# A change to a kernel

A Trainium2 kernel in raw Bass. Each change is traced through the code before it is run; then its result is given, and at the end why.

## The inputs

From the reference program:

~~~python
D_MODEL = 1024
BATCH = 1
SEQ = 512
DEPTH = 2
MIX_WIDTH = D_MODEL
M_HEADS = 4
M_HEAD_DIM = (MIX_WIDTH // 2) // M_HEADS
M_WIDTH = M_HEADS * M_HEAD_DIM
A_HEADS = 8
A_HEAD_DIM = (MIX_WIDTH - M_WIDTH) // A_HEADS
A_WIDTH = A_HEADS * A_HEAD_DIM
D_FF = 4 * D_MODEL
CONV_WIDTH = 5
M_CHUNK = 64
DILATED_PATTERNS = ((128, 1), (512, 4), (2048, 16))
BAND_BLOCK = 64
ROPE_THETA = 10000.0
NORM_EPS = 1e-6
NEG_INF = -1e30
IN_SPLITS = (M_WIDTH, M_WIDTH, M_WIDTH, M_WIDTH, 2 * M_HEADS, 2 * M_HEADS, A_WIDTH, A_WIDTH, A_WIDTH)
IN_WIDTH = 4 * M_WIDTH + 4 * M_HEADS + 3 * A_WIDTH
DEPTH_2 = 1
CTX_LEN = 256
GRID_W = 64
N_MOD = 6
EPS = 1e-6
DA_HEADS = 8
DA_QK = 64
DA_V = 2 * DA_QK
DA_QK_COLS = DA_HEADS * 2 * DA_QK
DA_WIDTH = DA_HEADS * DA_V
ROPE_FREQS = DA_QK // 4
Q_BLOCK = 128
RW_HEADS = 16
RW_HEAD = 64
RW_WIDTH = RW_HEADS * RW_HEAD
RW_W_LORA = 64
RW_A_LORA = 64
RW_G_LORA = 128
RW_SHIFT_CH = 3 * RW_WIDTH + RW_W_LORA + RW_A_LORA + RW_G_LORA
L2_EPS = 1e-12
def setup_inputs(seed=0):
    out = dict(first_inputs(seed))
    for name, value in second_inputs(seed + 1).items():
        if name != "x":
            out[name + "_2"] = value
    return out
def setup_inputs(seed=0):
    import zlib
    import numpy as np
    out = dict(_drawn_inputs(seed))
    spreads = {}
    factors = {'gate_i_b': 8.0,
     'head_norm_g': 3.387,
     'b_mod_2': 3.077,
     'norm1_g_2': 3.926,
     'q_norm_g_2': 25.964,
     'k_norm_g_2': 25.741,
     'diff_out_g_2': 39.896,
     'rw_w_up_2': 5.708,
     'rw_a_up_2': 4.034,
     'rw_ln_g_2': 54.44,
     'rw_ln_b_2': 64.0,
     'norm2_g_2': 24.112,
     'diff_lambda_2': 3.581,
     'rw_a0_2': 2.791}
    for name, (base, spread) in spreads.items():
        noise = np.random.default_rng([zlib.crc32(name.encode()), seed]).standard_normal(out[name].shape)
        drawn = base * np.exp(spread * noise) if base else spread * noise
        out[name] = jnp.asarray(drawn.astype(out[name].dtype))
    for name, factor in factors.items():
        out[name] = (out[name] * factor).astype(out[name].dtype)
    return out
~~~

## The kernel

This version passes the check below. Parts that the changes do not touch are left out, as marked.

~~~python
from contextlib import ExitStack
import concourse.bass as bass
from concourse import mybir
F32 = mybir.dt.float32
F32R = mybir.dt.float32r
U32 = mybir.dt.uint32
I32 = mybir.dt.int32
ALU = mybir.AluOpType
ACT = mybir.ActivationFunctionType
AX = mybir.AxisListType
P = 128
D = 1024
DC = D // P
S = 512
ST = S // P
# ... lines 16 to 18 left out
BANKS = 8
# ... lines 20 to 41 left out
    def __init__(self, pairs, after, wait=None):
        super().__init__(pairs)
        self.after, self.wait = after, wait
# ... lines 45 to 47 left out
        self.wait = wait
class Share:
    def __init__(self, arena):
        self.arena, self.at = arena, 0
# ... lines 52 to 91 left out
    def after(self, ins):
        self.n += 1
        ins.then_inc(self.sem, 1)
        self.eng.wait_ge(self.sem, self.base + self.n)
# ... lines 96 to 119 left out
class NormLead(Side):
# ... lines 121 to 123 left out
        self.nc, self.T, self.x, self.xn, self.gain, self.hT = nc, T, x, xn, gain, hT
# ... lines 125 to 128 left out
    def lead_scalar(self, act, chain):
# ... lines 130 to 134 left out
        nc.scalar.activation(stats[:, 1, :], stats[:, 3, :], ACT.Sqrt).then_inc(self.root_taken, 1)
        act.wait_ge(self.inverse_ready, 1)
        nc.scalar.activation(xn[:, 3, :], x[:, 3, :], ACT.Copy, scale=stats[:, 2, 3:4]).then_inc(self.rows_scaled, 1)
    def lead_vector(self, dve, chain):
# ... lines 139 to 145 left out
        dve.wait_ge(self.root_taken, 1)
# ... lines 147 to 152 left out
        psum, ident = self.T["psum"], self.T["ident"]
# ... lines 154 to 167 left out
            self.nc.vector.scalar_tensor_tensor(self.hT.lo[:, c, :], self.T["psum"][:, c, :], self.gain(c),
                                                self.hT.hi[:, c, :].bitcast(F32), ALU.mult, ALU.subtract
                                                ).then_inc(self.operand_ready, 1)
# ... lines 171 to 173 left out
class MlpSide(NormLead):
    SLOTS, TILES = 2, 3 * DC
# ... lines 176 to 190 left out
    def load(self, act, m):
        if m >= self.SLOTS:
            act.wait_ge(self.mod_summed, self.sums_before(m - self.SLOTS + 1))
        self.nc.scalar.dma_start(self.slots[m % self.SLOTS], self.weights[m // DC, m % DC]
                                 ).then_inc(self.mod_loaded[m % self.SLOTS], 16)
    def scalar(self, act, chain, b, g):
# ... lines 197 to 204 left out
        if h == self.at(self.TILES - 1) + 1:
            act.wait_ge(self.mod_summed, self.sums_before(self.TILES))
# ... lines 207 to 209 left out
    def vector(self, dve, chain, b, g):
        h = ST * b + g
        for m in range(self.TILES):
            if self.at(m) == h:
                dve.wait_ge(self.mod_loaded[m % self.SLOTS], 16 * (m // self.SLOTS + 1))
# ... lines 215 to 220 left out
        before = self.sums_before(m) + which
# ... lines 222 to 226 left out
class ModulatedLead(NormLead):
# ... lines 228 to 231 left out
    def bind(self, landed, *sems):
        NormLead.bind(self, landed, *sems[:-1])
        self.whole_ready = sems[-1]
    def quarter_scalar(self, act, chain, q):
        for c in range(QC * q, QC * q + QC):
            act.wait_ge(self.whole_ready, c + 1)
            self.nc.scalar.copy(self.hT.hi[:, c, :], self.whole[:, c, :]).then_inc(self.hi_scaled, 1)
    def quarter_vector(self, dve, chain, q):
        nc, affine, whole = self.nc, self.affine, self.whole
        for c in range(QC * q, QC * q + QC):
            dve.wait_ge(self.transposed, c + 1)
            nc.vector.tensor_scalar(whole[:, c, :], self.T["psum"][:, c, :], affine[:, 0, c:c + 1],
                                    affine[:, 1, c:c + 1], ALU.mult, ALU.add).then_inc(self.whole_ready, 1)
# ... lines 245 to 248 left out
def gemm_phase(nc, psum, blocks, tail=None, raw_ring=RAW_RING, side=None, early=None, once=False):
    with ExitStack() as ctx:
# ... lines 251 to 264 left out
        for b, (src, groups) in enumerate(blocks):
            for g in groups(SplitBlock(ring, b)):
                g = tuple(g)
                bank, start, stop = g[5:8] if len(g) > 5 else (len(flat) % BANKS, True, True)
# ... lines 269 to 277 left out
        with Phase(nc, names + (side.names if side else [])) as (block, *sems):
# ... lines 279 to 337 left out
            def each(eng, which, split, chain, beside=None, ahead=None):
# ... lines 339 to 346 left out
                for b in range(len(blocks)):
                    groups = [i for i in range(len(flat)) if flat[i][0] == b]
                    for i in groups:
# ... lines 350 to 355 left out
                        _b, rows, cols, pairs, evac, e, bank = flat[i][:7]
                        if e == which and evac is not None:
# ... lines 358 to 363 left out
                            evac(chain, psum[0:rows, bank, 0:cols]).then_inc(emptied[e], 1)
# ... lines 365 to 408 left out
    psum, ident, x = T["psum"], T["ident"], T["x"]
    cols, stats = T["cols"], T["stats"]
    I = T["in"]
# ... lines 412 to 418 left out
    hT = sbuf_split(mixing, nc, "hT", [P, DC, S])
# ... lines 420 to 476 left out
        gemm_phase(nc, psum, blocks, raw_ring=2, side=side)
# ... lines 478 to 496 left out
        hT = sbuf_split(ctx, nc, "hT_mlp", [P, DC, S])
# ... lines 498 to 532 left out
        gemm_phase(nc, psum, blocks, tail=low_part, raw_ring=2,
                   side=MlpSide(nc, T, x, xn, gain(8), hT, I["w_mod"][l], T["cond_d"].to_broadcast([P, 2, D]),
                                T["cols_d"][l]))
# ... lines 536 to 667 left out
def mlstm_phase(nc, T, side, qkpad, v_ext, mo, y, aqk, qp):
    psum, ident = T["psum"], T["ident"]
    maskF, maskB, selneg = T["maskF"], T["maskB"], T["selneg"]
    SCALE = M_DIM ** -0.5
    with ExitStack() as ctx:
# ... lines 673 to 688 left out
        with Phase(nc, names) as (block, cols_transposed, cols_copied, scores_ready, maxima_ready, diagonal_ready,
# ... lines 690 to 700 left out
            def _(dve):
# ... lines 702 to 750 left out
                def gated(h):
                    dve.wait_ge(root_taken, h + 1)
# ... lines 753 to 774 left out
            def _(act):
# ... lines 776 to 791 left out
                def root(h):
# ... lines 793 to 797 left out
                    nc.scalar.activation(ss[:, h % 2, 1, :], ss[:, h % 2, 0, :], ACT.Sqrt, bias=eps[:],
                                         scale=1.0 / M_DIM).then_inc(root_taken, 1)
# ... lines 800 to 807 left out
            def _(pe):
# ... lines 809 to 815 left out
                def scores(h):
                    for j in range(ST):
                        if h:
                            pe.wait_ge(prod_ready, 8 * h - ST + j + 1)
                        nc.tensor.matmul(psum[:, j, :], qk[:, 4 + h, j * P:(j + 1) * P], qk[:, h, :],
                                         start=True, stop=True).then_inc(scores_ready, 1)
# ... lines 822 to 850 left out
def attention_phase(nc, T, aqk, av, qp, y, yT, weights):
    psum, ident, amask = T["psum"], T["ident"], T["amask"]
# ... lines 853 to 856 left out
    with ExitStack() as ctx:
# ... lines 858 to 866 left out
        with Phase(nc, names) as (block, y_turned, y_rounded, y_low, scores_ready, scores_masked,
# ... lines 868 to 886 left out
            def _(pe):
# ... lines 888 to 892 left out
                def scores(u):
                    h, i = divmod(u, ST)
                    if u >= 2:
                        pe.wait_ge(scores_masked, u - 1)
                    if h >= 2:
                        pe.wait_ge(q_padded, h - 1)
                    nc.tensor.matmul(psum[:, u % 2, :], qp[:, h % 2, i * P:(i + 1) * P], aqk[:, 4 + h // 2, :],
                                     start=True, stop=True).then_inc(scores_ready, 1)
# ... lines 901 to 964 left out
            def _(act):
# ... lines 966 to 971 left out
                def copy(u):
                    h, i = divmod(u, ST)
                    act.wait_ge(probs_turned, u + 1)
                    if h >= 2:
                        act.wait_ge(values_ready, h - 1)
                    nc.scalar.copy(pT[:, h % 2, :, i * P:(i + 1) * P],
                                   psum[:, 2 + u % 2, :].rearrange("p (k q) -> p k q", k=ST)
                                   ).then_inc(turned_copied, 1)
                def out_part(pair):
                    act.wait_ge(values_ready, 2 * pair + 2)
                    for mine, sums in halves(pair):
                        nc.scalar.copy(yT.hi[mine, MC + pair, :], sums).then_inc(out_rounded, 1)
                for v in range(UNITS + 7):
                    if v < UNITS:
                        probs(v)
                    if v < MC:
                        act.wait_ge(y_turned, v + 1)
                        nc.scalar.copy(yT.hi[:, v, :], psum[:, 8 - MC + v, :]).then_inc(y_rounded, 1)
# ... lines 990 to 1027 left out
PEER_HEADS, N_KEYS, TOPK = 8, 128, 16
SLOTS = PEER_HEADS * TOPK
RING = 6
def modulation_phase(nc, T, x, xn, sb):
    I, psum, affine, gate_rows, ident = T["in"], T["psum"], T["affine"], T["gate_rows"], T["ident"]
# ... lines 1033 to 1041 left out
    with Phase(nc, names) as (block, cols_loaded, fg_loaded, ctx_loaded, small_loaded, ones_set, squares_summed,
# ... lines 1043 to 1069 left out
        def _(act):
# ... lines 1071 to 1074 left out
            nc.scalar.activation(st[:, 1, :], st[:, 3, :], ACT.Sqrt).then_inc(root_taken, 1)
# ... lines 1076 to 1087 left out
        def _(dve):
            chain = Chain(dve, vec_step)
            def final_norm():
# ... lines 1091 to 1096 left out
                dve.wait_ge(root_taken, 1)
# ... lines 1098 to 1145 left out
class HeadNorm(Side):
# ... lines 1147 to 1185 left out
    def scalar(self, act, chain, b, g):
        if (b, g) in self.SQUARE_AT:
            self.square(act, self.SQUARE_AT[b, g])
        if (b, g) in self.FIRST_AT and self.FIRST_AT[b, g] < len(self.jobs):
            n = self.FIRST_AT[b, g]
            act.wait_ge(self.sums_ready, n + 1)
            self.nc.scalar.activation(self.ss[:, 2 + n % 2, :], self.ss[:, n % 2, :], ACT.Sqrt
                                      ).then_inc(self.root_taken, 1)
# ... lines 1194 to 1207 left out
    def scale(self, dve, chain, n):
# ... lines 1209 to 1211 left out
        inverse = self.ss[:, n % 2, :]
        dve.wait_ge(self.root_taken, n + 1)
        nc.vector.reciprocal(inverse, self.ss[:, 2 + n % 2, :]).then_inc(self.inverse_ready, 1)
# ... lines 1215 to 1235 left out
class ModulatedHeads(HeadNorm):
# ... lines 1237 to 1243 left out
        self.psum, self.affine, self.xn, self.whole, self.hT = T["psum"], T["affine"], xn, whole, hT
# ... lines 1245 to 1253 left out
    def gpsimd(self, pool):
# ... lines 1255 to 1259 left out
        for c in range(DC):
            pool.wait_ge(self.whole_ready, c + 1)
# ... lines 1262 to 1274 left out
    def quarter_scalar(self, act, chain, q):
        for c in range(QC * q, QC * q + QC):
            act.wait_ge(self.whole_ready, c + 1)
            self.nc.scalar.copy(self.hT.hi[:, c, CTX:], self.whole[:, c, CTX:]).then_inc(self.hi_scaled, 1)
    def quarter_vector(self, dve, chain, q):
        for c in range(QC * q, QC * q + QC):
            dve.wait_ge(self.transposed, c + 1)
            self.modulate(self.whole[:, c, CTX:], self.psum[:, c, :], 0, c).then_inc(self.whole_ready, 1)
# ... lines 1283 to 1298 left out
    def scalar(self, act, chain, b, g):
        HeadNorm.scalar(self, act, chain, b, g)
        if b == 0 and g in self.CTX_AT:
# ... lines 1302 to 1304 left out
            self.nc.scalar.copy(self.hT.hi[:, both, 0:CTX], self.whole[:, both, 0:CTX]).then_inc(self.ctx_high, 1)
# ... lines 1306 to 1337 left out
def diff_attention_phase(nc, T, qT, kT, v, neg, qp, oa, sq, gates_d, weights):
    psum, ident = T["psum"], T["ident"]
    SCALE = DA_QK ** -0.5
    UNITS = DA_HEADS * ST
    with ExitStack() as ctx:
# ... lines 1343 to 1353 left out
        with Phase(nc, names) as (block, scores0_ready, scores1_ready, max0_taken, max1_taken, probs0_ready,
# ... lines 1355 to 1373 left out
            def _(pool):
                for u in range(UNITS):
                    h, i = divmod(u, ST)
                    for m in range(2):
# ... lines 1378 to 1380 left out
                        nc.gpsimd.tensor_copy(qp[mine, u % 4, m, :], qT[mine, i, h, :]).then_inc(q_padded, 1)
            @block.tensor
            def _(pe):
                def scores(m):
                    def step(u):
                        h, i = divmod(u, ST)
                        if u >= 1:
                            pe.wait_ge(probs_ready[m], u)
                        pe.wait_ge(q_padded, 2 * u + m + 1)
                        for a, b in ((0, 512), (512, N_ALL)):
                            last = nc.tensor.matmul(S_of(m)[:, a:b], qp[:, u % 4, m, :], kT[:, a // P:b // P, h, :],
                                                    start=True, stop=True)
                        last.then_inc(scores_ready[m], 1)
                    return step
# ... lines 1395 to 1452 left out
            def _(act):
# ... lines 1454 to 1465 left out
                def copy(u):
                    act.wait_ge(turned_ready, u + 1)
                    if u >= 2:
                        act.wait_ge(values_ready, u - 1)
                    nc.scalar.copy(pT[:, u % 2, :], turned).then_inc(turned_copied, 1)
# ... lines 1471 to 1475 left out
class MixerSpill(Side):
    SLOTS = 4
# ... lines 1478 to 1487 left out
    def bind(self, landed, *sems):
        self.landed = landed
        self.slot_spilled = sems[:self.SLOTS]
        (self.heads_spilled, self.constants_loaded, self.zeroed, self.share_kept, self.mean_ready, self.root_taken, self.inverse_ready,
         self.rows_scaled) = sems[self.SLOTS:]
# ... lines 1493 to 1500 left out
    def lead_vector(self, dve, chain):
        nc, sq, og = self.nc, self.sq, self.og
        nc.vector.tensor_scalar(sq[:, 1, :], sq[:, 0, :], 1.0 / P, EPS, ALU.mult, ALU.add).then_inc(self.mean_ready, 1)
        dve.wait_ge(self.root_taken, 1)
        nc.vector.reciprocal(sq[:, 0, :], sq[:, 2, :]).then_inc(self.inverse_ready, 1)
        nc.vector.tensor_scalar(og[:], og[:], 1.0 - LAM_INIT, None, ALU.mult).then_inc(self.inverse_ready, 1)
    def lead_scalar(self, act, chain):
        act.wait_ge(self.mean_ready, 1)
        self.nc.scalar.activation(self.sq[:, 2, :], self.sq[:, 1, :], ACT.Sqrt).then_inc(self.root_taken, 1)
# ... lines 1510 to 1521 left out
    def slot_free(self, eng, n):
        if n >= self.SLOTS:
            eng.wait_ge(self.slot_spilled[n % self.SLOTS], 16 * (n // self.SLOTS))
    def gpsimd(self, pool):
# ... lines 1526 to 1530 left out
        for n, (b, g, to, width) in enumerate(self.tiles):
            self.landed(pool, b, g)
            nc.gpsimd.dma_start(to, self.slot(n)).then_inc(self.slot_spilled[n % self.SLOTS], 16)
# ... lines 1534 to 1538 left out
        for i in range(self.SLOTS):
            pool.wait_ge(self.slot_spilled[i], 16 * (len(self.tiles) // self.SLOTS))
# ... lines 1541 to 1561 left out
def rwkv_phase(nc, T, R, lora, gd, ob_d, weights):
    psum, ident, cst = T["psum"], T["ident"], R["cst"]
    I = T["in"]
# ... lines 1565 to 1568 left out
    orders = [list(range(NCH)), list(range(CCH - 1, -1, -1)) + list(range(NCH - 1, CCH - 1, -1))]
# ... lines 1570 to 1572 left out
    qr, wq, wb, wk, wV = R["qr"], R["wq"], R["wb"], R["wk"], R["wV"]
# ... lines 1574 to 1628 left out
    with Phase(nc, names) as (
# ... lines 1630 to 1877 left out
        def _(act):
            def solve(k, u):
                lv, step, b = solve_step(k)
                if k >= 3 and lv <= LEVELS and step == 0:
                    n = 15 * u + 3 * (lv - 1) + b + 1
                    act.wait_ge(u_ready, n)
                    nc.scalar.copy(flat4(U[:, batch(b)]), psum[:, b, :]).then_inc(u_copied, 1)
            def fill(k, u):
                b, which = divmod(k - 3, 3)
                if which == 1:
                    act.wait_ge(b_turned, 3 * u + b + 1)
                    nc.scalar.copy(flat4(wbt[:, u % 2, batch(b)]), psum[:, 3, :]).then_inc(bt_copied, 1)
                elif which == 2:
                    act.wait_ge(k_turned, 3 * u + b + 1)
                    nc.scalar.copy(flat4(wkt[:, u % 2, batch(b)]), psum[:, 3, :]).then_inc(kt_copied, 1)
            def scan(k, u):
                n, step = divmod(k, 3)
                c = orders[u % 2][n]
                if step == 0:
                    act.wait_ge(w_ready, 12 * u + n + 1)
                    nc.scalar.copy(wW[:], psum[:, 4, 0:P]).then_inc(w_copied, 1)
                elif step == 1:
                    act.wait_ge(n_ready, 12 * u + n + 1)
                    nc.scalar.copy(wN[:], psum[:, 4, P:2 * P]).then_inc(n_copied, 1)
# ... lines 1902 to 1906 left out
            def widen_q(half, u):
# ... lines 1908 to 1911 left out
                nc.scalar.copy(wq[at, u % 2, :, half, :], cells(qr[at, 0, 0:N_ALL])).then_inc(q_widened, 1)
# ... lines 1913 to 1939 left out
            def tile_copies(k, g):
# ... lines 1941 to 1945 left out
                nc.scalar.copy(wV[64:P, g % 2, batch(b), 1, :], turned[64:P, :, 1, :]).then_inc(v_copied, 1)
# ... lines 1947 to 1949 left out
                else:
                    nc.scalar.copy(wV[0:64, g % 2, 0:3, 0, :], turned[0:64, 1:4, 0, :]).then_inc(v_copied, 1)
                    nc.scalar.copy(wV[0:64, g % 2, NCH - 1, 0, :], turned[0:64, 0, 0, :]).then_inc(v_copied, 1)
# ... lines 1953 to 1995 left out
        def _(dve):
# ... lines 1997 to 2037 left out
            def fill(k, u):
                b, which = divmod(k - 3, 3)
# ... lines 2040 to 2052 left out
            def outputs(j, u):
# ... lines 2054 to 2056 left out
                at = slice(x0 * P, (x0 + 4) * P)
# ... lines 2058 to 2064 left out
            def prepare(k, u):
                g, d = divmod(u, 2)
# ... lines 2067 to 2072 left out
                elif k == 4:
                    dve.wait_ge(sums_ready, u + 1)
                    nc.vector.tensor_tensor(dec[:], Lc[:], dec[:], ALU.subtract).then_inc(less_ready, 1)
                elif k == 7:
# ... lines 2077 to 2079 left out
                elif k == 8:
                    nc.vector.tensor_scalar(aa[:], aa[:], prm[:, g, 5:6], prm[:, g, 9:10], ALU.mult, ALU.add
                                            ).then_inc(a_ready, 1)
                elif k == 9:
# ... lines 2084 to 2086 left out
                elif k == 12:
# ... lines 2088 to 2092 left out
                elif k == 13:
                    dve.wait_ge(exps_ready, 3 * u + 2)
                    nc.vector.tensor_tensor(qr[:, r_slot(u), CTX:N_ALL], zr[:], eR[:, CTX:], ALU.mult).then_inc(r_ready, 1)
                elif k in (20, 21):
                    h = k - 20
                    at = slice(64 * h, 64 * h + 64)
# ... lines 2099 to 2104 left out
                elif k in (23, 24):
                    h = k - 23
                    at = slice(64 * h, 64 * h + 64)
# ... lines 2108 to 2112 left out
                elif k == 22:
# ... lines 2114 to 2128 left out
            def norms(k, g):
# ... lines 2130 to 2132 left out
                elif k in NORM_AT:
# ... lines 2134 to 2136 left out
                elif k == 35:
                    dve.wait_ge(inverse_ready, 3 * g + 3)
                    nc.vector.tensor_tensor(kk[:], kr[:], nrm[:], ALU.mult).then_inc(kk_ready, 1)
            def finals(k, g):
# ... lines 2141 to 2143 left out
                elif k == 13:
# ... lines 2145 to 2148 left out
                elif k == 14:
                    dve.wait_ge(centred, g + 1)
                    nc.vector.tensor_tensor(sq[:], yb[:], yb[:], ALU.mult).then_inc(sq_ready, 1)
                elif k in (18, 20):
                    h = (k - 18) // 2
                    at = slice(256 * h, 256 * h + 256)
                    dve.wait_ge(ln_root, g + 1)
                    nc.vector.reciprocal(sq[:, at], sq[:, at]).then_inc(ln_inverse, 1)
                elif k == 21:
                    dve.wait_ge(ln_inverse, 2 * g + 2)
                    nc.vector.tensor_tensor(yb[:], yb[:], sq[:], ALU.mult).then_inc(normed, 1)
                elif k == 23:
# ... lines 2161 to 2163 left out
                elif k == 25:
                    dve.wait_ge(scaled, g + 1)
                    nc.vector.tensor_tensor(yb[:], yb[:], bonus[:, g % 2, :], ALU.add).then_inc(added, 1)
                elif k == 27:
# ... lines 2168 to 2193 left out
class MergeOperands(Side):
# ... lines 2195 to 2219 left out
    def high(self, act, n):
# ... lines 2221 to 2227 left out
        self.nc.scalar.copy(self.operands[(n // DC) % 2].hi[:, n % DC, :], self.source(n)).then_inc(self.hi_split, 1)
# ... lines 2229 to 2251 left out
def rwkv_constants():
# ... lines 2253 to 2270 left out
    out["reset"] = np.broadcast_to((tt % L_CH != 0).astype(f), (P, N_ALL)).copy()
# ... lines 2272 to 2288 left out
def peer_phases(nc, T, x, out):
    with ExitStack() as ctx:
# ... lines 2291 to 2293 left out
        sel = sb("sel_idx", [P, ST, SLOTS], I32)
        gate = sb("sel_gate", [P, ST, SLOTS])
        qT = sb("qT_p", [P, 2 * PEER_HEADS, S])
        hT = sb("hT_p", [P, DC, S])
        search = Search(nc, T, qT, sel, gate, sb)
        expert_phase(nc, T, x, h, hT, search, sel, gate, out, sb)
class Search:
    AHEAD = 4
    def __init__(self, nc, T, qT, sel, gate, sb):
        self.nc, self.psum, self.qT, self.sel, self.gate = nc, T["psum"], qT, sel, gate
        self.keys = sb("keys", [P, 2 * PEER_HEADS, N_KEYS])
        self.iota = sb("iota16", [P, TOPK])
        self.loads = [(self.keys[:], T["in"]["peer_keys"]), (self.iota[:], T["in"]["iota16"])]
        self.sc = sb("key_scores", [P, 2, N_KEYS])
        self.top = sb("top_val", [P, 2, TOPK])
        self.topi = sb("top_pos", [P, 2, TOPK], U32)
        self.topf = sb("top_posf", [P, 2, TOPK])
        self.cand = sb("cand", [P, TOPK * TOPK])
        self.best = sb("best", [P, 2, TOPK])
        self.besti = sb("best_pos", [P, TOPK], U32)
        self.hi = sb("pos_hi", [P, 2, TOPK], U32)
        self.hif = sb("pos_hif", [P, 2, TOPK])
# ... lines 2316 to 2331 stand in the diff
        nc = self.nc
        chain.after(nc.vector.max(v16[:, 0:8], vals))
        chain.after(nc.vector.max_index(i16[:, 0:8], v16[:, 0:8], vals))
        chain.after(nc.vector.match_replace(vals, v16[:, 0:8], vals, -3e38))
# ... lines 2336 to 2339 left out
    def top_of_head(self, chain, h):
        first = self.top[:, 0, :].rearrange("p (a o) -> p a o", o=1).to_broadcast([P, TOPK, TOPK])
        second = self.top[:, 1:2, :].to_broadcast([P, TOPK, TOPK])
        chain.after(self.nc.vector.tensor_tensor(self.cand[:].rearrange("p (a b) -> p a b", a=TOPK), first, second,
                                                 ALU.add))
        self.top16(chain, self.cand[:], self.best[:, h % 2, :], self.besti[:])
    def numbers(self, chain, h):
        nc, hi, hif, pick, found = self.nc, self.hi, self.hif, self.pick, self.found
        t, hd = divmod(h, PEER_HEADS)
# ... lines 2349 to 2352 left out
        for w in range(2):
            rank = hif[:, w, :].rearrange("p (k o) -> p k o", o=1).to_broadcast([P, TOPK, TOPK])
            io = self.iota[:].rearrange("p (o a) -> p o a", o=1).to_broadcast([P, TOPK, TOPK])
            chain.after(nc.vector.tensor_tensor(pick[:], rank, io, ALU.is_equal))
            places = self.topf[:, w, :].rearrange("p (o a) -> p o a", o=1).to_broadcast([P, TOPK, TOPK])
            chain.after(nc.vector.tensor_tensor(pick[:], pick[:], places, ALU.mult))
            chain.after(nc.vector.reduce_sum(found[:, w, :], pick[:], AX.X))
        chain.after(nc.vector.scalar_tensor_tensor(found[:, 0, :], found[:, 0, :], float(N_KEYS),
                                                   found[:, 1, :], ALU.mult, ALU.add))
        return nc.vector.tensor_copy(self.sel[:, t, hd * TOPK:(hd + 1) * TOPK], found[:, 0, :])
# ... lines 2363 to 2366 left out
    def gates(self, chain, h):
        nc, den, best = self.nc, self.den, self.best[:, h % 2, :]
        t, hd = divmod(h, PEER_HEADS)
        chain.after(nc.vector.reduce_sum(den[:, h % 2, 0:1], best, AX.X))
        chain.after(nc.vector.reciprocal(den[:, h % 2, 1:2], den[:, h % 2, 0:1]))
        return nc.vector.tensor_scalar(self.gate[:, t, hd * TOPK:(hd + 1) * TOPK], best, den[:, h % 2, 1:2], None,
                                       ALU.mult)
def expert_phase(nc, T, x, h, hT, search, sel, gate, out, sb):
    I, psum, ident, stats = T["in"], T["psum"], T["ident"], T["stats"]
    scale_of, shift_of = (T["affine"][:, 2, i, :] for i in range(2))
    qT, keys = search.qT, search.keys
    BATCH = 4
# ... lines 2379 to 2385 stand in the diff
    dots = sb("dots", [P, 2, BATCH])
    g1 = sb("g1", [P, 2, BATCH])
    g2 = sb("g2", [P, 2, BATCH])
    diag = sb("diag", [P, 2 * BATCH, P])
    wq = sb("wq", [P, WR, DC, P])
    warm = sb("warm", [P, 1])
    UN = ST * SLOTS
    HEADS = ST * PEER_HEADS
    BPH = TOPK // BATCH
    LATER = slice(P, S)
    with Phase(nc, [f"row_landed{i}" for i in range(RB)] + [f"wq_landed{i}" for i in range(WR)] +
               ["keys_landed", "warm_set", "warmed", "first_squared", "squared", "mean_ready", "root_taken", "inverse_ready",
                "first_scaled", "row_scaled", "row_turned", "whole_ready", "back_turned", "h_ready", "wq_used", "query_ready",
                "query_taken", "later_ready", "later_taken",
                "dot_taken", "inner_ready", "tanh_ready", "weights_ready", "diag_ready", "row_used", "tile_ready",
                "tile_taken", "out_written", "scores_ready", "scores_copied", "shifted", "exps_ready", "chosen",
                "gate_ready", "vec_step"]) as (block, *sems):
        row_landed, wq_landed = sems[:RB], sems[RB:RB + WR]
        (keys_landed, warm_set, warmed, first_squared, squared, mean_ready, root_taken, inverse_ready,
         first_scaled, row_scaled, row_turned, whole_ready, back_turned, h_ready, wq_used, query_ready, query_taken, later_ready,
# ... lines 2406 to 2411 stand in the diff
            return psum[:, pair(t) + c // 4, (c % 4) * P:(c % 4 + 1) * P]
# ... lines 2413 to 2419 stand in the diff
                if n >= WR:
                    sp.wait_ge(wq_used, n - WR + 1)
                sp.dma_start(wq[:, n % WR], I["peer_wq"][n % TILES]).then_inc(wq_landed[n % WR], 16)
            weight(0)
# ... lines 2424 to 2430 stand in the diff
                sp.dma_start(out[:, t, :], x[:, t, :]).then_inc(out_written, 16)
            sp.wait_ge(out_written, 16 * ST)
        @block.gpsimd
        def _(pool):
            nc.gpsimd.memset(warm[:], 1.0).then_inc(warm_set, 1)
            for n in range(UN):
                t, s = divmod(n, SLOTS)
                if s % TOPK == 0:
                    pool.wait_ge(chosen, n // TOPK + 1)
# ... lines 2440 to 2445 left out
        def _(dve):
# ... lines 2447 to 2450 left out
            def inverse(a, b):
                nc.vector.reciprocal(stats[:, 2, a:b], stats[:, 1, a:b]).then_inc(inverse_ready, 1)
            def first_tile():
# ... lines 2454 to 2457 left out
                dve.wait_ge(root_taken, 1)
                inverse(0, 1)
                dve.wait_ge(inverse_ready, 1)
                nc.vector.tensor_scalar(h[:, 0, :], x[:, 0, :], stats[:, 2, 0:1], None, ALU.mult
                                        ).then_inc(first_scaled, 1)
                dve.wait_ge(row_turned, 1)
                for c in range(DC // 2):
                    nc.vector.tensor_scalar(hT[:, c, 0:P], chunk(0, c), scale_of[:, c:c + 1], shift_of[:, c:c + 1],
# ... lines 2466 to 2471 stand in the diff
                    dve.wait_ge(h_ready, 2 * t + 2)
                dve.wait_ge(row_landed[n % RB], 16 * (n // RB + 1))
                if n >= 1:
                    dve.wait_ge(dot_taken, n)
                if s % BATCH == 0 and n >= 2 * BATCH:
                    dve.wait_ge(weights_ready, n // BATCH - 1)
                nc.vector.scalar_tensor_tensor(prod[:], rows[:, n % RB, 0:D], 1.0, h[:, t, :], ALU.mult, ALU.mult,
                                               accum_out=dots[:, (n // BATCH) % 2, s % BATCH:s % BATCH + 1]
                                               ).then_inc(dot_taken, 1)
            def gelu(b):
                zz, u1, u2 = dots[:, b % 2, :], g1[:, b % 2, :], g2[:, b % 2, :]
                t, s = divmod(b * BATCH, SLOTS)
                dve.wait_ge(dot_taken, (b + 1) * BATCH)
# ... lines 2485 to 2487 left out
                chain.after(nc.vector.scalar_tensor_tensor(u2, zz, 0.5, gate[:, t, s:s + BATCH], ALU.mult, ALU.mult))
                dve.wait_ge(tanh_ready, b + 1)
                if b >= 2:
                    dve.wait_ge(diag_ready, (b - 1) * BATCH)
                nc.vector.scalar_tensor_tensor(u2, u1, 1.0, u2, ALU.add, ALU.mult).then_inc(weights_ready, 1)
            def search_step(hd, k):
                if k == 0:
                    dve.wait_ge(scores_ready, hd + 1)
                    search.copy_scores(hd).then_inc(scores_copied, 1)
                    dve.wait_ge(scores_copied, hd + 1)
                if k < 2:
                    search.top_of_set(chain, k)
                elif k == 2:
                    search.top_of_head(chain, hd)
                else:
                    search.shift(chain, hd).then_inc(shifted, 1)
                    search.numbers(chain, hd).then_inc(chosen, 1)
            def open_gates(hd):
                dve.wait_ge(exps_ready, hd + 1)
                search.gates(chain, hd).then_inc(gate_ready, 1)
                dve.wait_ge(gate_ready, hd + 1)
            def take(t):
                dve.wait_ge(tile_ready, t + 1)
                acc = psum[:, 2 * (t % 2):2 * (t % 2) + 2, :].rearrange("p b n -> p (b n)")
                chain.after(nc.vector.tensor_tensor(xt[:], acc, T["gate_rows"][:, 1, :], ALU.mult))
                nc.vector.tensor_tensor(x[:, t, :], x[:, t, :], xt[:], ALU.add).then_inc(tile_taken, 1)
                dve.wait_ge(tile_taken, t + 1)
# ... lines 2515 to 2523 stand in the diff
            for b in range(ST * NBT):
                for i in range(BATCH):
                    dot(b * BATCH + i)
                gelu(b)
                nxt = b // BPH + 2
                if b % BPH == 0 and nxt <= HEADS:
                    open_gates(nxt - 1)
                if nxt < HEADS:
# ... lines 2532 to 2536 left out
        def _(act):
            def whole(t, c):
                nc.scalar.activation(hT[:, c, own(t)], chunk(t, c), ACT.Identity, bias=shift_of[:, c:c + 1],
                                     scale=scale_of[:, c:c + 1]).then_inc(whole_ready, 1)
# ... lines 2541 to 2544 left out
            def scaled_row(t):
                if t == 1:
                    act.wait_ge(inverse_ready, 2)
                nc.scalar.activation(h[:, t, :], x[:, t, :], ACT.Copy, scale=stats[:, 2, t:t + 1]
                                     ).then_inc(row_scaled, 1)
            def take_query(j):
                act.wait_ge(query_ready, j + 1)
                nc.scalar.copy(qT[:, j, 0:P], psum[:, 2 + j % 2, 0:P]).then_inc(query_taken, 1)
            def take_back(t):
                for half in range(2):
# ... lines 2555 to 2563 stand in the diff
            act.wait_ge(warm_set, 1)
            nc.scalar.activation(warm[:], warm[:], ACT.Sqrt).then_inc(warmed, 1)
            nc.scalar.activation(h[:, 1, :], x[:, 1, :], ACT.Square, accum_out=stats[:, 0, 1:2]).then_inc(squared, 1)
            act.wait_ge(mean_ready, 1)
            nc.scalar.activation(stats[:, 1, 0:1], stats[:, 3, 0:1], ACT.Sqrt).then_inc(root_taken, 1)
            for t in range(2, ST):
                nc.scalar.activation(h[:, t, :], x[:, t, :], ACT.Square, accum_out=stats[:, 0, t:t + 1]
                                     ).then_inc(squared, 1)
            act.wait_ge(row_turned, 1)
            for c in range(DC // 2, DC):
# ... lines 2574 to 2602 stand in the diff
                                     ).then_inc(tanh_ready, 1)
                act.wait_ge(weights_ready, b + 1)
                for i in range(BATCH):
                    n = b * BATCH + i
                    if n >= 2 * BATCH:
# ... lines 2608 to 2616 stand in the diff
        @block.tensor
        def _(pe):
            def turn_row(t):
                if t == 0:
                    pe.wait_ge(first_scaled, 1)
                else:
                    pe.wait_ge(row_scaled, t)
                if t == 2:
                    pe.wait_ge(h_ready, 2)
                if t == 3:
                    pe.wait_ge(whole_ready, 2 * DC)
                for c in range(DC):
# ... lines 2629 to 2680 stand in the diff
            query(1)
            scores(0)
            query(2)
# ... lines 2684 to 2717 stand in the diff
                    pe.wait_ge(tile_taken, t - 1)
                for half in range(2):
                    last = nc.tensor.matmul(psum[:, 2 * (t % 2) + half, :], diag[:, n % (2 * BATCH), :],
                                            rows[:, n % RB, D + half * NB:D + (half + 1) * NB],
                                            start=(s == 0), stop=(s == SLOTS - 1))
                last.then_inc(row_used, 1)
                if s == SLOTS - 1:
                    pe.wait_ge(row_used, n + 1)
                    pe.sem_inc(tile_ready, 1)
def second_block_program(nc, T, out):
    I, psum, ident, x = T["in"], T["psum"], T["ident"], T["x"]
# ... lines 2729 to 2743 left out
    with ExitStack() as stage:
# ... lines 2745 to 2752 left out
        hT = sbuf_split(stage, nc, "hT_all", [P, DC, N_ALL])
# ... lines 2754 to 2756 left out
        def rows_of(dst, half, first_tile, tiles):
            def groups(w):
                res = []
                for t in range(tiles):
                    o = dst[:, t, half * NB:(half + 1) * NB]
                    ev = (lambda ch, acc, o=o: nc.vector.tensor_copy(o, acc)) if t % 2 == 0 else \
                        (lambda ch, acc, o=o: nc.scalar.copy(o, acc))
# ... lines 2764 to 2768 left out
        with ExitStack() as att:
# ... lines 2770 to 2786 left out
            def with_turns(groups, order):
                def both(w):
                    g = groups(w)
                    res = []
                    for item in order:
                        if item < AT:
                            res.append(g[item])
                        else:
                            n = item - AT
                            res += [(P, NB, heads.turns(n, half), lambda ch, acc, n=n, half=half: nc.scalar.copy(
# ... lines 2797 to 2807 left out
            qT = q[:].rearrange("p t (h s) -> p t h s", s=P)
# ... lines 2809 to 2812 left out
            diff_attention_phase(nc, T, qT, kT, v, lora[:, 388:389], sq[:].rearrange("p (u m q) -> p u m q", u=4, m=2),
# ... lines 2814 to 2817 left out
        R = {"cst": cst, "prm": share.take([DC, 10]), "up": share.take([2, 2, P]), "gup": share.take([DC, P]),
# ... lines 2819 to 2821 left out
        for n in ("wq", "wV"):
# ... lines 2823 to 2826 left out
        with ExitStack() as proj:
            def sbp(name, shape, dt=F32):
                return proj.enter_context(nc.sbuf_tensor(name, shape, dt))
            zt = sbp("z_ring", [P, MixerSpill.SLOTS, N_ALL])
# ... lines 2831 to 2941 left out
        gemm_phase(nc, psum, blocks, raw_ring=2, side=side, early=first_raw, once=True)
# ... lines 2943 to 3072 left out
    arrays, I, C = {}, {}, {}
    for group, dst in ((lay_out(v), I), (constants(), C)):
# ... lines 3075 to 3081 left out
~~~

## The check

Each version is built for the chip and then run in the instruction-level simulator with its race detector on. The run must end, and the outputs must be finite and agree with the reference within bounds. A version can fail by a data race, a semaphore race, a deadlock, NaN or inf, wrong values, a read of memory that it has not written, or a refusal by the build. The simulator fills memory that was never written with NaN and refuses most reads of bytes that still belong to an earlier tile.

## Change 1, to the kernel above

~~~diff
--- before.py
+++ after.py
@@ -2316,16 +2316,19 @@
         self.pick = sb("pick", [P, TOPK, TOPK])
         self.found = sb("found", [P, 2, TOPK])
         self.den = sb("gate_den", [P, 2, 2])
+    def scored(self, h):
+        at = 2 * N_KEYS * (h % 2)
+        return self.psum[:, 4 + (h % self.AHEAD) // 2, at:at + 2 * N_KEYS]
     def scores(self, h):
         t, hd = divmod(h, PEER_HEADS)
         for w in range(2):
-            last = self.nc.tensor.matmul(self.psum[:, 4 + h % self.AHEAD, w * P:(w + 1) * P],
+            last = self.nc.tensor.matmul(self.scored(h)[:, w * P:(w + 1) * P],
                                          self.qT[:, 2 * hd + w, t * P:(t + 1) * P], self.keys[:, 2 * hd + w, :],
                                          start=True, stop=True)
         return last
     def copy_scores(self, h):
         return self.nc.vector.tensor_copy(self.sc[:].rearrange("p w k -> p (w k)"),
-                                          self.psum[:, 4 + h % self.AHEAD, 0:2 * N_KEYS])
+                                          self.scored(h))
     def exps(self, h):
         return self.nc.scalar.activation(self.best[:, h % 2, :], self.best[:, h % 2, :], ACT.Exp)
     def top16(self, chain, vals, v16, i16):
@@ -2379,7 +2382,7 @@
     RB = 2 * BATCH + 2
     NBT = SLOTS // BATCH
     TILES = 2 * PEER_HEADS
-    WR, FIRST = 3, 2
+    WR, ALONE = 3, PEER_HEADS
     rows = sb("rows", [P, RB, 2 * D])
     prod = sb("uh", [P, D])
     xt = prod
@@ -2406,6 +2409,8 @@
          later_taken,
          dot_taken, inner_ready, tanh_ready, weights_ready, diag_ready, row_used, tile_ready, tile_taken, out_written,
          scores_ready, scores_copied, shifted, exps_ready, chosen, gate_ready, vec_step) = sems[RB + WR:]
+        def group(g):
+            return (ALONE + g, slice(0, S)) if g < ALONE else (g - ALONE, LATER)
         def pair(t):
             return 0 if t % 2 == 0 else 6
         def chunk(t, c):
@@ -2413,7 +2418,17 @@
         def own(t):
             return slice(t * P, (t + 1) * P)
         def back_pair(t):
-            return 0 if t in (0, 1, 3) else 6
+            return 0 if t == 0 else 6
+        def made(n):
+            return min(DC * ALONE, 5 * n // 4) + min(DC * ALONE, max(0, n - 4 * DC * ALONE // 5))
+        def last_slot(g):
+            return next(n for n in range(SLOTS) if made(n + 1) >= DC * (g + 1))
+        def after(n):
+            return (n + 8) // BATCH
+        def back_slot(t):
+            return 76 + 8 * t
+        def score_slot(hd):
+            return last_slot(2 * (hd - ALONE // 2) + 1) + 6 if hd < PEER_HEADS else TOPK * (hd - 3)
         @block.sync
         def _(sp):
             def weight(n):
@@ -2424,7 +2439,7 @@
             weight(1)
             for to, src in search.loads:
                 sp.dma_start(to, src).then_inc(keys_landed, 16)
-            for n in range(2, 2 * TILES):
+            for n in range(2, TILES + ALONE):
                 weight(n)
             for t in range(ST):
                 sp.wait_ge(tile_taken, t + 1)
@@ -2466,6 +2481,8 @@
                                             ALU.mult, ALU.add).then_inc(whole_ready, 1)
                 dve.wait_ge(squared, ST - 1)
                 mean(1, ST)
+                dve.wait_ge(root_taken, 2)
+                inverse(1, ST)
             def dot(n):
                 t, s = divmod(n, SLOTS)
                 if s == 0:
@@ -2515,9 +2532,6 @@
             first_tile()
             for k in range(BPH):
                 search_step(0, k)
-                if k == 0:
-                    dve.wait_ge(root_taken, 2)
-                    inverse(1, ST)
             for k in range(BPH):
                 search_step(1, k)
             open_gates(0)
@@ -2555,9 +2569,10 @@
                     act.wait_ge(back_turned, 2 * t + half + 1)
                     nc.scalar.copy(h[:, t, half * NB:(half + 1) * NB], psum[:, back_pair(t) + half, :]
                                    ).then_inc(h_ready, 1)
-            def take_later(j):
-                act.wait_ge(later_ready, j + 1)
-                nc.scalar.copy(qT[:, j, LATER], psum[:, 2 + j % 2, LATER]).then_inc(later_taken, 1)
+            def take_later(g):
+                act.wait_ge(later_ready, g + 1)
+                j, tokens = group(g)
+                nc.scalar.copy(qT[:, j, tokens], psum[:, 2 + g % 2, tokens]).then_inc(later_taken, 1)
             def open_exps(hd):
                 act.wait_ge(shifted, hd + 1)
                 search.exps(hd).then_inc(exps_ready, 1)
@@ -2574,29 +2589,23 @@
                 whole(0, c)
             act.wait_ge(mean_ready, 2)
             nc.scalar.activation(stats[:, 1, 1:ST], stats[:, 3, 1:ST], ACT.Sqrt).then_inc(root_taken, 1)
-            for j in range(4):
-                take_query(j)
+            take_query(0)
+            take_query(1)
+            scaled_row(1)
+            take_query(2)
+            take_query(3)
             take_back(0)
-            scaled_row(1)
-            for j in range(4, 6):
-                take_query(j)
+            scaled_row(2)
             whole_tile(1)
-            scaled_row(2)
-            for j in range(6, 10):
-                take_query(j)
+            take_query(4)
+            take_query(5)
+            scaled_row(3)
             whole_tile(2)
-            scaled_row(3)
-            for j in range(10, 14):
-                take_query(j)
+            take_query(6)
+            take_query(7)
+            open_exps(0)
             whole_tile(3)
-            for j in range(14, TILES):
-                take_query(j)
-            for t in range(1, ST):
-                take_back(t)
-            open_exps(0)
             open_exps(1)
-            for j in range(FIRST):
-                take_later(j)
             for b in range(ST * NBT):
                 act.wait_ge(inner_ready, b + 1)
                 nc.scalar.activation(g1[:, b % 2, :], g1[:, b % 2, :], ACT.Tanh, scale=0.7978845608028654
@@ -2608,9 +2617,12 @@
                         act.wait_ge(row_used, n - 2 * BATCH + 1)
                     nc.scalar.activation(diag[:, n % (2 * BATCH), :], ident[:], ACT.Copy,
                                          scale=g2[:, b % 2, i:i + 1]).then_inc(diag_ready, 1)
-                j = FIRST + (b - 3) // 2
-                if b >= 3 and b % 2 and j < TILES:
-                    take_later(j)
+                for g in range(TILES):
+                    if after(last_slot(g)) == b:
+                        take_later(g)
+                for t in range(1, ST):
+                    if after(back_slot(t)) == b:
+                        take_back(t)
                 nxt = b // BPH + 2
                 if b % BPH == BPH - 1 and nxt < HEADS:
                     open_exps(nxt)
@@ -2629,52 +2641,55 @@
                     last = nc.tensor.transpose(chunk(t, c), h[:, t, c * P:(c + 1) * P], ident[:])
                 last.then_inc(row_turned, 1)
             def turn_back(t):
-                pe.wait_ge(whole_ready, DC * (t + 1))
-                if t >= 1:
+                if t == 0:
+                    pe.wait_ge(whole_ready, DC)
+                elif t == 1:
                     pe.wait_ge(whole_ready, DC * ST)
-                if t == 3:
-                    pe.wait_ge(h_ready, 4)
+                else:
+                    pe.wait_ge(h_ready, 2 * t)
                 for half in range(2):
                     for c in range(4):
                         last = nc.tensor.transpose(psum[:, back_pair(t) + half, c * P:(c + 1) * P],
                                                    hT[:, 4 * half + c, own(t)], ident[:])
                     last.then_inc(back_turned, 1)
-            def product(j, c, tokens):
-                n = j if tokens.start == 0 else TILES + j
+            def product(n, bank, c, tokens):
                 if c == 0:
                     pe.wait_ge(wq_landed[n % WR], 16 * (n // WR + 1))
-                last = nc.tensor.matmul(psum[:, 2 + j % 2, tokens], wq[:, n % WR, c, :], hT[:, c, tokens],
+                return nc.tensor.matmul(psum[:, bank, tokens], wq[:, n % WR, c, :], hT[:, c, tokens],
                                         start=(c == 0), stop=(c == DC - 1))
-                return last
             def query(j):
+                if j == 0:
+                    pe.wait_ge(whole_ready, DC)
                 if j >= 2:
                     pe.wait_ge(query_taken, j - 1)
                 for c in range(DC):
-                    if j == 0:
-                        pe.wait_ge(whole_ready, DC)
-                    last = product(j, c, slice(0, P))
+                    last = product(j, 2 + j % 2, c, slice(0, P))
                 last.then_inc(query_ready, 1)
                 pe.wait_ge(query_ready, j + 1)
                 pe.sem_inc(wq_used, 1)
-            def later(j, c):
+            def later(g, c):
                 if c == 0:
-                    if j < 2:
-                        pe.wait_ge(query_taken, TILES)
+                    if g == 0:
+                        pe.wait_ge(whole_ready, DC * ST)
+                    if g < 2:
+                        pe.wait_ge(query_taken, ALONE)
                     else:
-                        pe.wait_ge(later_taken, j - 1)
-                last = product(j, c, LATER)
+                        pe.wait_ge(later_taken, g - 1)
+                j, tokens = group(g)
+                last = product(ALONE + g, 2 + g % 2, c, tokens)
                 if c == DC - 1:
                     last.then_inc(later_ready, 1)
-                    pe.wait_ge(later_ready, j + 1)
+                    pe.wait_ge(later_ready, g + 1)
                     pe.sem_inc(wq_used, 1)
             def scores(hd):
-                t, j = divmod(hd, PEER_HEADS)
                 if hd == 0:
                     pe.wait_ge(keys_landed, 32)
-                if t == 0:
-                    pe.wait_ge(query_taken, 2 * j + 2)
+                if hd < ALONE // 2:
+                    pe.wait_ge(query_taken, 2 * hd + 2)
                 else:
-                    pe.wait_ge(later_taken, 2 * j + 2)
+                    pe.wait_ge(later_taken, min(2 * (hd - ALONE // 2) + 2, TILES))
+                if hd >= search.AHEAD:
+                    pe.wait_ge(scores_copied, hd - search.AHEAD + 1)
                 search.scores(hd).then_inc(scores_ready, 1)
             turn_row(0)
             query(0)
@@ -2684,34 +2699,30 @@
             query(3)
             scores(1)
             turn_back(0)
+            turn_row(1)
             query(4)
             query(5)
-            turn_row(1)
-            for j in range(6, 10):
-                query(j)
+            scores(2)
             turn_row(2)
-            for j in range(10, 14):
-                query(j)
+            query(6)
+            query(7)
+            scores(3)
             turn_row(3)
-            query(14)
-            query(15)
-            for t in range(1, ST):
-                turn_back(t)
-            pe.wait_ge(h_ready, 2 * ST)
-            for hd in range(2, search.AHEAD):
-                scores(hd)
-            for j in range(FIRST):
-                for c in range(DC):
-                    later(j, c)
             for n in range(UN):
                 t, s = divmod(n, SLOTS)
-                if n % TOPK == 0 and n // TOPK < HEADS - search.AHEAD:
-                    pe.wait_ge(scores_copied, n // TOPK + 1)
-                    scores(n // TOPK + search.AHEAD)
-                if n < DC * (TILES - FIRST):
-                    later(FIRST + n // DC, n % DC)
+                for hd in range(search.AHEAD, HEADS):
+                    if score_slot(hd) == n:
+                        scores(hd)
+                if n < SLOTS:
+                    for k in range(made(n), made(n + 1)):
+                        later(k // DC, k % DC)
+                for k in range(1, ST):
+                    if back_slot(k) == n:
+                        turn_back(k)
                 pe.wait_ge(row_landed[n % RB], 16 * (n // RB + 1))
                 pe.wait_ge(diag_ready, n + 1)
+                if n == 0:
+                    pe.wait_ge(whole_ready, 3 * DC)
                 if n == SLOTS:
                     pe.wait_ge(later_taken, TILES)
                 if s == 0 and t >= 2:
~~~

### Trace

1. The hunks, in order.
- `scored(h)`: scores move from bank `4 + h % 4` to bank `4 + (h % 4) // 2`, columns 256*(h%2) onward; `scores` and `copy_scores` use it.
- `FIRST` becomes `ALONE = 8`; new `group`, `made`, `last_slot`, `after`, `back_slot`, `score_slot`; `back_pair` is 0 only for t = 0, otherwise banks 6 and 7.
- SP loads 24 weights into the 3-slot `wq`, down from 32.
- DVE: `inverse(1, ST)` moves into `first_tile`.
- ACT: `take_later(g)` takes grouped tokens; the prologue is reordered; `take_later` and `take_back(1..3)` go into the batch loop.
- PE: new waits in `turn_back`, `product`, `query`, `later` and `scores`; reordered prologue; scheduled slots; a `whole_ready` wait at n = 0.

2. Weight ring. Queries use n = 0..7. Group g uses n = 8+g, and SP loads `peer_wq[n % 16]`: n = 8..15 give j = 8..15, and n = 16..23 give j = 0..7. `group` names the same j. SP waits `wq_used >= n - 2`, which PE raises after each query or group completes. Total uses: 8 + 16 = 24. Closed.

3. Prologue deadlock? ACT's second Sqrt needs `mean_ready 2`, from DVE in `first_tile`; DVE then waits `root_taken 2` and does `inverse(1, ST)`. ACT's `scaled_row(1)` waits `inverse_ready 2`. PE goes turn_row(0), q0, q1, s0, q2, q3, s1, back 0, row 1, q4, q5, s2, row 2, q6, q7, s3, row 3. ACT takes q0, q1, scales row 1, takes q2, q3, back 0, scales row 2, whole 1, q4, q5, row 3, whole 2, q6, q7. For example, s2 needs `query_taken 6`, behind whole_tile(1), whose row 1 is already turned. `open_exps(0)` needs only scores(0). No cycle in the printed waits; `whole_tile`'s own wait is left out.

4. Banks 0, 1, 6 and 7. turn_back(0) waits `whole_ready 8`, so row 0 is drained. turn_row(2) waits `h_ready 2`, so back 0 is drained. turn_row(3) waits `whole_ready 16`, so row 1 has left 6 and 7. At n = 0, `later(0, 0)` waits `whole_ready 32`, so row 2 has left banks 0 and 1 before the diag matmuls start there. turn_back(1) also waits 32; turn_back(2) waits `h_ready 4`, and turn_back(3) waits 6. The removed `pe.wait_ge(h_ready, 2 * ST)` is covered. Closed.

5. Groups. `made`: 5n//4 up to 64, then one per slot from n = 51. last_slot(0) = 6, (1) = 12, (7) = 51, (8) = 58, (15) = 114. Does a take deadlock PE? Take g stands at ACT batch (L+8)//4; its last diag n = 4b+3 waits `row_used >= 4b - 4`, at most L+4. PE first demands `later_taken g+1` in later(g+2), which starts at slot 13 for g = 0 (L = 6) and at 59 for g = 7 (L = 51). Both are beyond L+4. Group 15 is taken at batch 30, which needs `row_used` 116; PE's wait for 16 is at n = 128. Banks 2 and 3 alternate, and `later_taken g-1` frees each. Closed.

6. Query contents for scores. Heads 4..7 read j = 8..15 at tokens 0..127, from groups 0..7; the wait is `2*(hd-4)+2`, so hd = 4 waits 2. Head 8 reads j = 0, 1 at LATER, from groups 8 and 9; it waits 10. Head 12 onwards waits 16. Slots: hd 4 at 18, 5 at 31, 6 at 44, 7 at 57, 8 at 80, 9 at 96, 31 at 448. Every head is issued before DVE's copy at batch 4(hd-2) can block PE. Operands are written in time. Closed.

7. Back tiles. Slots 84, 92 and 100, taken at batches 23, 25 and 27. turn_back(2) at slot 92 needs take_back(1) at batch 23, whose diags need `row_used` 88. Closed; tile 1's dots start at n = 128 and wait `h_ready 4`.

8. Scores PSUM. Head 0 is bank 4 columns 0..255, head 1 bank 4 columns 256..511, heads 2 and 3 bank 5. Byte reuse is four heads apart: `pe.wait_ge(scores_copied, hd - search.AHEAD + 1)`. Does that wait also separate the other head of the same bank? The Trainium skill's PSUM page says that two engines on the same bank and quadrant collide even at disjoint columns, and nothing arbitrates. So each even head's DVE copy must be ordered against PE's write of the following odd head.

9. First pair. PE's scores(1) waits `query_taken 4`; DVE's copy of head 0 waits `scores_ready 1`. ACT's takes 2 and 3 depend on `query_ready` and on `inverse_ready 2`, which DVE raises in `first_tile`, before `copy_scores(0)`. Nothing on PE waits `scores_copied` for hd < 4. So copy_scores(0) reading bank 4 and scores(1) writing bank 4 are unordered. The time between them is filled by scaled_row(1) and two takes, so an actual overlap there is uncertain, but no semaphore excludes it.

10. Middle pair, heads 6 and 7 in bank 5. scores(7) is at slot 57 and waits `scores_copied 4` (heads 0..3) and `later_taken 8`, taken at batch 14. DVE copies head 6 at batch 16, after gelu(16), which waits `tanh_ready 17`; ACT reaches that after the batch 15 diags, the last of which waits `row_used 56`. PE may then be at slot 56 or 57 just as DVE copies. Neither direction is fixed.

11. Late pair, heads 8 and 9 in bank 4. scores(9) is at slot 96 and waits `scores_copied 6` (heads 0..5). Copy of head 8 follows gelu(24), after dots 96..99. PE needs only diags through 95 to reach slot 96, while DVE is free to copy once dots 99 and tanh 25 are through. The same holds for each later odd head: slot 16(hd-3) against batch 4(hd-3), the same batch index. These are many chances for a real overlap.

12. Do even heads add more? scores(12) at slot 144 shares bank 4 with head 9, copied at batch 28; PE has passed diag 144, which follows batch 35. Ordered. Only the even copy against the next odd write is open.

13. Weighing. Weight indices, group schedule, row and back banks, and deadlock counts close. The fault left is the shared score bank: DVE reads one half while PE may write the other, with `scores_copied` covering only the same half four heads back. The former layout gave each of the four heads in flight its own bank. A detector that judges by ordering would meet it first at scores(1) against copy_scores(0); one that judges only overlapping time might miss some pairs, or all of them. The forecast is a PSUM bank conflict, with a pass the main alternative.

Verdict before the run: it fails with a data race (chance of passing: 42 in 100).

### Result

The version failed with a data race.

~~~text
PsumBankConflict: PSUM bank conflict (core 0): PE WRITE(psum) and the earlier DVE READ(psum) both use PSUM bank 4, partitions 0-31, and nothing orders them: the earlier instruction is DVE instruction #3080 and engine PE is only synchronized with DVE instructions through #3079.
Prior Instruction I-27854 : DVE TensorCopy wait:S[scores_ready_13]>=1 out=[dt.float32@key_scores_set:[[256, 128], [1, 256]]] in=[dt.float32@psum_set+2048:[[4096, 128], [1, 256]]]  update:S[scores_copied_13]++1
Current Instruction I-34694 :  PE Matmult wait:S[query_taken_13]>=4 out=[dt.float32@psum_set+2304:[[4096, 128], [1, 128]]] in=[dt.float32@keys_set+256:[[2048, 128], [1, 128]], dt.float32@qT_p_set+1024:[[8192, 128], [1, 128]]] start_tensor_calc=True stop_tensor_calc=True tile_size=(128, 128) tile_position=(0, 0) 
~~~

## Trying a fix

Step 9 found it: DVE #3080, `copy_scores(0)`, reads bank 4; PE's I-34694, `scores(1)`, writes it at byte 2304 after waiting only `query_taken` 4. Steps 10 and 11 repeat it. The even copy must follow the odd write; waiting in DVE keeps four heads in two banks.

~~~diff
--- before.py
+++ after.py
@@ -2510,5 +2510,5 @@
             def search_step(hd, k):
                 if k == 0:
-                    dve.wait_ge(scores_ready, hd + 1)
+                    dve.wait_ge(scores_ready, hd // 2 * 2 + 2)
                     search.copy_scores(hd).then_inc(scores_copied, 1)
                     dve.wait_ge(scores_copied, hd + 1)
~~~

Each even copy now follows both writes of its bank; step 12's path through the diags orders the next pair after the odd copy. The risk is deadlock. Head 4's copy, likely at batch 8, waits for slot 31, whose group 3 ACT takes after batch 8's diags; those need only `row_used` 28 and weights already issued. Head 8's copy needs slot 96, where scores precede the diag wait. All 32 counts are reachable. A hidden second fault remains the main doubt. Chance of passing: 85 in 100.

The patched version passed the check.

The run confirms the cure in the check; the patched version was not run on a chip. All four score slots in two banks stay. An even copy may no longer overlap the next head's scores. The forecast's batch 8 guesses at the left-out `search_step` calls and says "likely"; the batches of step 12, on which it also leans, rest on the same lines. Two slips: "at byte 2304" is false; 2304 counts float32 elements, 2048 being bank 4's start (4 × 512). And "must follow" is stricter than the rule, which asks only that the two be ordered, one way or the other.

## Why change 1 failed

The rule is in the message and on the PSUM page: two engines need ordering per bank and quadrant, even at disjoint columns. The original kernel gave each of the four heads in flight its own bank, with a `scores_copied` wait before reuse.

On a chip an overlap raises `PSUM_COLLISION` and spoils the read; whether this pair overlaps there was not run.

The trace in hindsight. The forecast was right, and step 9 decided it. Details of two steps are false, without harm to the verdict. Step 5 says that PE first demands `later_taken` g+1 in `later(g+2)`; for odd g up to 7 a score comes sooner, so `scores(7)` demands 8 at slot 57, before `later(9)` at slot 59, and 57 is still beyond L+4 = 55. Step 1 lists new waits in `product` and `query`: the only wait of `product`, on `wq_landed`, is an unchanged line, and `query` only has its `whole_ready` wait moved ahead of the loop.

Step 10's "Neither direction is fixed" rested on left-out lines. The copy of head 6 follows dots 64 to 67. If the unprinted Pool lines reuse a row slot only after its use, row 67 (RB = 10) needs row 57 used, and `scores(7)` is issued before that use, so this pair would be ordered, and the fix's "Steps 10 and 11 repeat it" would hold for step 11 alone. Step 11 survives the same test: row 99 would need only row 89 used, while `scores(9)` stands at slot 96.

The result settles step 13's doubt: the detector judges by ordering. The failing run did not reach the later pairs of step 11; the patched version orders every even copy after the odd write.

To carry over. When PSUM tiles of several pipeline steps are packed into one bank, check that each engine's accesses to the bank, reads and writes alike, are ordered against another engine's accesses to the same bank and quadrant, whichever columns they touch. A semaphore that guards reuse of the same bytes is not enough.
